# A change to a kernel

A Trainium2 kernel in raw Bass. Each change is traced through the code before it is run; then its result is given, and at the end why.

## The inputs

From the reference program:

~~~python
D_MODEL = 1024
BATCH = 1
SEQ = 1024
DEPTH = 1
CTX_LEN = 256
GRID_W = 64
MIX_W = D_MODEL
GDN_W = MIX_W // 2
SGU_W = MIX_W - GDN_W
HEAD_DIM = 128
GDN_HEADS = GDN_W // HEAD_DIM
SGU_GROUP = 128
SGU_GROUPS = SGU_W // SGU_GROUP
SGU_CHUNK = 128
DELTA_CHUNK = 64
CONV_W = 3
N_EXPERTS = 32
TOP_K = 4
D_FF = D_MODEL
SWIGLU_LIMIT = 7.0
SWIGLU_ALPHA = 1.702
MOE_BLOCK = 128
NORM_EPS = 1e-6
QKV_COLS = 3 * GDN_W
STATE_COLS = QKV_COLS + 4 * GDN_HEADS
Z_END = STATE_COLS + GDN_W
U_END = Z_END + SGU_W
PROJ_COLS = U_END + SGU_W
kernel_name = "hybrid_gdn_sgu_moe_prefix_dit"
_drawn_inputs = setup_inputs
def setup_inputs(seed: int = 0) -> dict:
    key = jax.random.key(seed)
    ks = jax.random.split(key, 24)
    D = D_MODEL
    nrm = lambda k, shape, s: jax.random.normal(k, shape, jnp.float32) * s
    dt = jnp.exp(jax.random.uniform(ks[10], (DEPTH, 2, GDN_HEADS), jnp.float32,
                                    minval=math.log(1e-3), maxval=math.log(1e-1)))
    return {
        "x": nrm(ks[0], (BATCH, SEQ, D), 1.0),
        "c": nrm(ks[1], (BATCH, D), 1.0),
        "ctx": nrm(ks[2], (BATCH, CTX_LEN, D), 1.0),
        "c_ctx": nrm(ks[3], (D,), 1.0),
        "w_ada": nrm(ks[4], (DEPTH, D, 6 * D), D ** -0.5),
        "b_ada": nrm(ks[5], (DEPTH, 6 * D), 0.02),
        "norm_g": 1.0 + nrm(ks[6], (DEPTH, 4, D), 0.05),
        "w_in": nrm(ks[7], (DEPTH, D, PROJ_COLS), D ** -0.5),
        "conv_w": nrm(ks[8], (DEPTH, CONV_W, QKV_COLS), CONV_W ** -0.5),
        "a_log": jnp.log(jax.random.uniform(ks[9], (DEPTH, 2, GDN_HEADS), jnp.float32, minval=1.0, maxval=16.0)),
        "dt_bias": dt + jnp.log(-jnp.expm1(-dt)),
        "gdn_norm_g": 1.0 + nrm(ks[11], (DEPTH, HEAD_DIM), 0.05),
        "sgu_ln_g": 1.0 + nrm(ks[12], (DEPTH, SGU_GROUPS, SGU_GROUP), 0.05),
        "sgu_ln_b": nrm(ks[13], (DEPTH, SGU_GROUPS, SGU_GROUP), 0.02),
        "sgu_w": nrm(ks[14], (DEPTH, SGU_GROUPS, SGU_CHUNK, SGU_CHUNK), SGU_CHUNK ** -0.5),
        "sgu_b": 1.0 + nrm(ks[15], (DEPTH, SGU_GROUPS, SGU_CHUNK), 0.1),
        "w_out": nrm(ks[16], (DEPTH, MIX_W, D), MIX_W ** -0.5),
        "router_w": nrm(ks[17], (DEPTH, D, N_EXPERTS), D ** -0.5),
        "router_b": nrm(ks[18], (DEPTH, N_EXPERTS), 0.01),
        "w_gu": nrm(ks[19], (DEPTH, N_EXPERTS, D, 2 * D_FF), D ** -0.5),
        "b_gu": nrm(ks[20], (DEPTH, N_EXPERTS, 2 * D_FF), 0.02),
        "w_down": nrm(ks[21], (DEPTH, N_EXPERTS, D_FF, D), D_FF ** -0.5),
        "b_down": nrm(ks[22], (DEPTH, N_EXPERTS, D), 0.02),
    }
def setup_inputs(seed=0):
    import zlib
    import numpy as np
    out = dict(_drawn_inputs(seed))
    spreads = {}
    factors = {'sgu_ln_b': 2.713, 'b_gu': 6.06, 'b_down': 8.0}
    for name, (base, spread) in spreads.items():
        noise = np.random.default_rng([zlib.crc32(name.encode()), seed]).standard_normal(out[name].shape)
        drawn = base * np.exp(spread * noise) if base else spread * noise
        out[name] = __import__('jax').numpy.asarray(drawn.astype(out[name].dtype))
    for name, factor in factors.items():
        out[name] = (out[name] * factor).astype(out[name].dtype)
    return out
~~~

## The kernel

This version passes the check below. Parts that the changes do not touch are left out, as marked.

~~~python
import concourse.bass as bass
from concourse import mybir
from concourse.alu_op_type import AluOpType as ALU
from contextlib import ExitStack
F32 = mybir.dt.float32
BF16 = mybir.dt.bfloat16
F16 = mybir.dt.float16
I32 = mybir.dt.int32
U32 = mybir.dt.uint32
ACT = mybir.ActivationFunctionType
AX = mybir.AxisListType
P = 128
D = 1024
KD = D // P
SEQ, CTX = 1024, 256
NT = SEQ // P
# ... lines 17 to 22 left out
NE, TOPK = 32, 4
# ... lines 24 to 28 left out
NADA = 6 * D // 512
# ... lines 30 to 36 left out
B = 64
MAXB = SEQ * TOPK // B + NE - 1
# ... lines 39 to 44 stand in the diff
        self.eng, self.sem, self.n, self.base = eng, sem, 0, 0
    def __call__(self, ins):
        ins.then_inc(self.sem, 1)
        self.n += 1
        self.eng.wait_ge(self.sem, self.base + self.n)
    def turn(self, t, per):
        self.start, self.per, self.before = self.n, per, self.base
# ... lines 52 to 56 left out
class Event:
    def __init__(self, sem, per):
        self.sem, self.per = sem, per
    def ahead(self, eng):
        eng.sem_inc(self.sem, self.per)
    def now(self, eng, s, j):
        eng.wait_ge(self.sem, s * self.per + (self.per + j + 1))
    def before(self, eng, s, j):
        eng.wait_ge(self.sem, s * self.per + (j + 1))
class Chain:
    def __init__(self, eng, sem, per):
        self.eng, self.sem, self.per = eng, sem, per
    def turn(self, t):
        self.t, self.n = t, 0
    def __call__(self, ins):
        ins.then_inc(self.sem, 1)
        self.n += 1
        self.eng.wait_ge(self.sem, self.t * self.per + self.n)
    def end(self):
        assert self.n == self.per, (self.n, self.per)
def reached(eng, sem, t, per, j):
    if isinstance(t, int) and t * per + j <= 0:
        return
    eng.wait_ge(sem, t * per + j)
def hybrid_block(nc, x, c, ctx_in, c_ctx, w_ada, b_ada, norm_g, w_in, conv_w, a_log, dt_bias,
# ... lines 82 to 84 left out
    with es:
        def sb(name, shape, dt=F32):
            return es.enter_context(nc.sbuf_tensor(name, shape, dt))
        def sem(name):
            return es.enter_context(nc.semaphore(name))
        W = sb("weights", [P, 6 * SLOT])
# ... lines 91 to 95 left out
        def slot(i):
            return W[:, i * SLOT:(i + 1) * SLOT]
# ... lines 98 to 102 left out
        xs = QK[:, 0:4 * D].rearrange("p (b d) -> p b d", b=4)
        junk = QK[:, 4 * D:5 * D]
        rows = QK[:, 5 * D:5 * D + 256].rearrange("p (a b) -> p a b", a=2)
        modrow = QK[:, 5 * D + 384:6 * D + 384].rearrange("p (a b) -> p a b", a=2)
        tail = QK[:, 6 * D + 384:6 * D + 384 + 5 * 512]
        wbah, wbal = (QK[:, 10 * D - 128 + 64 * i:10 * D - 64 + 64 * i].bitcast(F16).rearrange("p (k b) -> p k b", k=KD)
                      for i in range(2))
        h32 = [a.rearrange("p (k t) -> p k t", k=KD) for a in (QK[:, 9 * D - 128:10 * D - 128], QK[:, 14 * D:15 * D])]
# ... lines 111 to 133 left out
        ssq = sb("ssq", [P, 16])
        rst = sb("rst", [P, 16])
# ... lines 136 to 138 left out
        eps_c = sb("eps_c", [P, 1])
# ... lines 140 to 150 left out
        (xr, on, mixT, x1, h2, g1row, junk2, h2T, h2s) = carve(
            QK[:], [2 * D, 2 * 512, 2 * 512, 2 * D, 2 * D, D, D, 2 * D, 2 * D])
# ... lines 153 to 155 left out
        pairs = mixT, W[:, SLOT + 256:SLOT + 1280]
# ... lines 157 to 161 left out
        bgu_raw, sc2row, sh2row = carve(W[:], [2 * D, D, D])
        wo = [HT[:, i * SLOT:(i + 1) * SLOT].rearrange("p (k n) -> p k n", k=KD) for i in range(2)]
        woh, wol = ([W[:, at:at + SLOT // 2].bitcast(F16).rearrange("p (k n) -> p k n", k=KD) for at in places]
# ... lines 165 to 175 left out
        (xg, xT, gate_n, up_n, sig_n, act_n, ahl, yT, ysb) = carve(
            QK[:], [D, 512, 512, 512, 512, 512, 512, 512, D])
# ... lines 178 to 182 left out
        def chunk_at(c):
            return (W[:, c * 2048 + 1024 * i:c * 2048 + 1024 * (i + 1)].bitcast(F16) for i in range(2))
        ghi, glo = zip(*[[a.rearrange("p (b f) -> p b f", b=2) for a in chunk_at(c)] for c in range(GK)])
        dhi, dlo = zip(*[[a.rearrange("p (j n) -> p j n", j=2) for a in chunk_at(GK + c)] for c in range(DK)])
        gstage = [HT[:, i * 2048:(i + 1) * 2048] for i in range(GS)]
        dstage = [QK[:, 7168 + i * 2048:7168 + (i + 1) * 2048] for i in range(4)]
        hotB, hotS, hotE = (W[:, at:at + NT * TOPK * n // 2] for at, n in ((8192, NB), (10240, B), (14336, NB)))
        hotG = [W[:, 22528 + 1024 * i:23552 + 1024 * i] for i in range(2)]
        hotS, hotE, hotB, *hotG = (a.bitcast(F16).rearrange("p (m c) -> p m c", m=NT * TOPK)
                                   for a in (hotS, hotE, hotB, *hotG))
        work = W[:, 12288:12288 + NT * TOPK * NE]
        yin = [QK[:, 1536 + i * D:1536 + (i + 1) * D] for i in range(5)] + [W[:, 16384 + i * D:16384 + (i + 1) * D] for i in range(3)]
        lgm = W[:, 4096:4096 + NT * NE].rearrange("p (n e) -> p n e", n=NT)
        bdn = QK[0:3 * NE, 13312:13312 + D]
        bd3 = QK[0:3 * NE, 14336:14848].bitcast(F16)
        gT3 = QK[0:3 * NE, 14848:15360].bitcast(F16)
        work = work.rearrange("p (n k e) -> p n k e", n=NT, k=TOPK)
# ... lines 200 to 205 stand in the diff
        top_i = sb("top_i", [P, 8], U32)
        top_f = sb("top_f", [P, 8])
# ... lines 208 to 230 left out
        x1_d = nc.dram_tensor("x1_scratch", (SEQ, D), F32, kind="Internal").ap()
        h2_d = nc.dram_tensor("h2_scratch", (SEQ + B, 2 * D), F16, kind="Internal").ap()
        y_d = nc.dram_tensor("y_scratch", (SEQ + B, D), F32, kind="Internal").ap()
        g_d = nc.dram_tensor("decay_rows", (DIRS, NA * DIRS * H, P), F32, kind="Internal").ap()
        b_d = nc.dram_tensor("beta_rows", (NA * DIRS * H, P), F32, kind="Internal").ap()
        grows = QK[0:NA * DIRS * H, 5 * D + 384:5 * D + 640].rearrange("p (r q) -> p r q", r=DIRS)
        brows = QK[0:NA * DIRS * H, 5 * D + 640:5 * D + 768]
        zero = W[:, 20 * 512:22 * 512]
        pieces = [HT[:, i * 512:(i + 1) * 512] for i in range(20)] + [W[:, i * 512:(i + 1) * 512] for i in range(24)]
# ... lines 240 to 287 left out
        s_idle = sem("unread")
# ... lines 289 to 309 left out
        e_vn = Event(sem("new_values_ready"), 2)
        e_o = Event(sem("output_and_update_done"), 2)
# ... lines 312 to 318 stand in the diff
        s_os = sem("o_roots_ready")
        s_on = sem("o_gated")
# ... lines 321 to 350 left out
        s_dlo = sem("down_low_halves_ready")
# ... lines 352 to 355 left out
        s_gr = sem("gate_up_read")
# ... lines 357 to 359 left out
        s_ah = sem("activation_high_half_ready")
        s_al = sem("activation_low_half_ready")
        s_dn = sem("down_chunk_done")
        s_yT = sem("yT_ready")
        s_ty = sem("y_transposed")
        s_yc = sem("y_scaled_and_scatter_rows_named")
# ... lines 366 to 372 left out
        s_yin = [sem("y_start_stored"), sem("y_start_rest_stored")]
        s_x1l = sem("x1_loaded")
# ... lines 375 to 381 stand in the diff
            if r == 0:
                return s
            return s * -1 + (NC + NA - 1 if out else NC - 1)
        def deltanet(eng, turn):
            with eng.Fori(0, NC) as s:
                turn(s, False)
            with eng.Fori(NC, NA) as s:
# ... lines 389 to 394 stand in the diff
            return ps[:, 4 * r + i, :].rearrange("p (h q) -> p h q", h=H)
        block = es.enter_context(nc.Block())
# ... lines 397 to 408 left out
        def chunk(w):
            return [W[:, (2 * (w % 3) + i) * SLOT // 2:(2 * (w % 3) + i + 1) * SLOT // 2].bitcast(F16)
# ... lines 411 to 416 left out
        square = QK[:, 14 * D:15 * D].rearrange("p (b c) -> p b c", b=2)
        norm = [slot(5)[:, 0:TOK], QK[:, 14 * D - TOK:14 * D]]
# ... lines 419 to 428 left out
        E_AT, NEW_AT, N_AT = 0, NB, 2 * NB
        MINB = SEQ * TOPK // B
        FIRST, PAIR, LAST = range(2), range(2, 4), range(4, GK)
        @block.sync
        def _(sp):
# ... lines 434 to 446 left out
            def load_rows(s, out):
                for r in range(DIRS):
                    n = chunk_of(s, r, out)
                    e_qd.before(sp, s, r)
                    sp.sem_inc(s_idle, 1)
# ... lines 452 to 454 left out
                    sp.sem_inc(s_idle, 1)
# ... lines 456 to 463 left out
            sp.dma_start(y_d[SEQ:, :], zero[0:B, :]).then_inc(s_zero, 16)
# ... lines 465 to 468 left out
            for i in range(2):
                sp.dma_start(wo[i], w_out[0, :, i * 512:(i + 1) * 512].rearrange("(k p) n -> p k n", p=P)).then_inc(s_wo[i], 16)
# ... lines 471 to 495 left out
            def load_gate_up(t):
                e = table(meta, t + E_AT, NE - 1)
                for k in range(GS, GK):
                    sp.wait_ge(s_glo, t * GK + (k - GS + 1))
                    sp.sem_inc(s_idle, 1)
                    gate_up_chunk(e, k)
                sp.sem_inc(s_idle, 1)
            def load_gate_up_ahead(t):
                after = table(next_of, t, MAXB)
                with sp.If(after <= nlast):
                    e = table(meta, after + E_AT, NE - 1)
                    for k in AHEAD:
                        sp.wait_ge(s_glo, t * GK + (k + GS + 1 if k + GS < GK else k + 1))
                        sp.sem_inc(s_idle, 1)
                        gate_up_chunk(e, k)
                sp.sem_inc(s_idle, 1)
            def load_down_ahead(t):
                after = table(next_of, t, MAXB)
# ... lines 514 to 520 stand in the diff
            AHEAD = (3, 4, 0, 1, 2)
            nprev = sp.value_load(meta[0:1, N_AT:N_AT + 1], min_val=MINB - 2, max_val=MAXB - 2)
            nlast = nprev + 1
# ... lines 524 to 531 left out
            for k in range(GS, GK):
# ... lines 533 to 538 left out
            with sp.If(table(meta, 1 + NEW_AT, 1) > 0):
# ... lines 540 to 542 left out
            with sp.If(table(meta, 2 + NEW_AT, 1) > 0):
                load_gate_up(2)
                load_gate_up_ahead(2)
            with sp.Fori(1, MAXB) as t:
                with sp.If(t <= nprev):
                    with sp.If(table(meta, t + NEW_AT, 1) > 0):
                        load_down_ahead(t)
                    with sp.If(table(meta, t + 2 + NEW_AT, 1) > 0):
                        load_gate_up(t + 2)
                        load_gate_up_ahead(t + 2)
            last = table(rank_of, nlast, NE - 1)
            for i in range(GS):
                sp.wait_ge(s_gst[i], last * 32 + 32 if i + GS < GK else last * 16 + 16)
                if i < DK:
                    sp.wait_ge(s_dst[i], last * 16 + 16)
                sp.sem_inc(s_idle, 1)
# ... lines 559 to 571 stand in the diff
        def _(pool):
            link = Link(pool, s_pool)
            link(pool.memset(ident[:], 0.0))
            link(pool.memset(ones[:], 1.0))
            link(pool.memset(eps_c[:], EPS))
# ... lines 577 to 601 left out
            for n in range(NT):
                pool.wait_ge(s_var, n + 1)
                link(pool.tensor_scalar(lrs[:], mv[:, :, 1], EPS, None, ALU.add))
# ... lines 605 to 613 left out
            def turn(s, out):
                for r in range(DIRS):
# ... lines 616 to 618 left out
                    pool.sem_inc(s_idle, 1)
                    e_qd.before(pool, s, r)
                    pool.sem_inc(s_idle, 1)
# ... lines 622 to 627 left out
                for l in range(LEVELS):
                    for r in range(DIRS):
                        d = dn[r]
                        if l == 0:
                            e_A.now(pool, s, r)
                            pool.sem_inc(s_idle, 1)
                        if l >= 3:
                            e_P.now(pool, s, 2 * (l - 3) + r)
                            pool.sem_inc(s_idle, 1)
                        elif l >= 1:
                            e_P.before(pool, s, 2 * (l + LEVELS - 4) + r)
                            pool.sem_inc(s_idle, 1)
# ... lines 640 to 644 left out
                        if l == 1 and out:
                            e_D.now(pool, s, r)
                            pool.sem_inc(s_idle, 1)
                            e_o.before(pool, s, r)
                            pool.sem_inc(s_idle, 1)
# ... lines 650 to 656 left out
            def store_y_start(n):
                pool.wait_ge(s_yev, n + 1)
                pool.dma_start(y_d[n * P:(n + 1) * P, :], yin[n]).then_inc(s_yin[n // 5], 16)
# ... lines 660 to 665 left out
            link(pool.tensor_scalar(code_f, block_f, -1.0, float(NE), ALU.mult, ALU.add))
# ... lines 667 to 669 left out
            link(pool.tensor_scalar(rank_f, rank_f, -1.0, None, ALU.add))
# ... lines 671 to 674 left out
            for table, j, step in ((rank_f, 0, float(NE)), (new_f, 2, 2.0), (new_f, 1, 2.0), (new_f, 0, 2.0)):
                link(pool.tensor_scalar(code_f[:, 0:NB - 2], code_f[:, 0:NB - 2], step, None, ALU.mult))
                link(pool.tensor_tensor(code_f[:, 0:NB - 2], code_f[:, 0:NB - 2], table[:, j:NB - 2 + j], ALU.add))
            link(pool.tensor_copy(code_of[:, 0:NB - 2], code_f[:, 0:NB - 2]))
            pool.sem_inc(s_meta, 1)
            nprev = pool.value_load(meta[0:1, N_AT:N_AT + 1], min_val=MINB - 2, max_val=MAXB - 2)
            nlast = nprev + 1
            def gather(t):
                reached(pool, s_tx, t, 1, 0)
                pool.wait_ge(s_ix, t + 1)
                pool.sem_inc(s_idle, 1)
                pool.indirect_dma_start(out=xg[0:B, :], out_offset=None, in_=h2_d,
# ... lines 687 to 700 stand in the diff
            gather(1)
            gather(2)
# ... lines 703 to 707 left out
            with pool.Fori(1, MAXB) as t:
                with pool.If(t <= nprev):
                    gather(t + 3)
                    low_act(t + 1)
                    scatter(t - 1)
# ... lines 713 to 722 stand in the diff
            def load_x(i):
                src = ctx_in[0, i * P:(i + 1) * P, :] if i < NC else x[0, (i - NC) * P:(i - NC + 1) * P, :]
# ... lines 725 to 735 left out
            def square_x(i):
# ... lines 737 to 739 left out
                link(act.activation(junk, xs[:, i % 2, :], ACT.Square, accum_out=ssq[:, i:i + 1]))
                act.activation(rst[:, i:i + 1], ssq[:, i:i + 1], ACT.Sqrt, scale=1.0 / D,
                               bias=eps_c[:, 0:1]).then_inc(s_ssq, 1)
# ... lines 743 to 838 left out
            for m in range(NG - G_QKV + 1):
                c, j = m // 3 - 2, m - 6
                if m % 3 == 0 and 0 <= j < NQK:
# ... lines 842 to 846 left out
                    act.activation(norm[c % 2], ps[:, 5:8, :].rearrange("p b c -> p (b c)")[:, 0:TOK], ACT.Sqrt,
                                   bias=eps_c[:, 0:1]).then_inc(s_rt, 1)
# ... lines 849 to 913 left out
            def o_roots(n):
                for h in range(H):
                    last = act.activation(junk2[:, 0:P], o_acc[:, n, h * P:(h + 1) * P], ACT.Square,
                                          accum_out=ssq[:, h:h + 1])
# ... lines 918 to 920 left out
                act.activation(rst[:, 0:H], ssq[:, 0:H], ACT.Sqrt, scale=1.0 / P, bias=eps_c[:, 0:1]).then_inc(s_os, 1)
# ... lines 922 to 931 left out
            def high_w_out(i):
                act.wait_ge(s_wo[i], 16)
# ... lines 934 to 950 left out
            for n in range(NT):
# ... lines 952 to 955 left out
                link(act.activation(junk2, ps[:, b:b + 2, :].rearrange("p b c -> p (b c)"), ACT.Square,
                                    scale=1.0 / WSCALE, accum_out=ssq[:, 8:9]))
                act.activation(rst[:, 8:9], ssq[:, 8:9], ACT.Sqrt, scale=1.0 / D, bias=eps_c[:, 0:1]).then_inc(s_yr, 1)
                act.wait_ge(s_yr, n + 1)
                act.wait_ge(s_x1, n + 1)
                link(act.activation(junk2, x1[:, n % 2, :], ACT.Square, accum_out=ssq[:, 9:10]))
                act.activation(rst[:, 9:10], ssq[:, 9:10], ACT.Sqrt, scale=1.0 / D, bias=eps_c[:, 0:1]).then_inc(s_x1r, 1)
# ... lines 963 to 980 left out
            nprev = act.value_load(meta[0:1, N_AT:N_AT + 1], min_val=MINB - 2, max_val=MAXB - 2)
            nlast = nprev + 1
# ... lines 983 to 990 left out
            def high_gate_up(t, r, k):
                act.wait_ge(s_gst[k % GS], (r * 2 + (k // GS)) * 16 + 16 if k % GS + GS < GK else r * 16 + 16)
                reached(act, s_gu, t, GK, k + 1 - GK)
                act.activation(ghi[k], gstage[k % GS].rearrange("p (f b) -> p b f", b=2), ACT.Copy,
# ... lines 995 to 1001 stand in the diff
                with act.If(wanted):
                    for k in part:
                        high_gate_up(t, r, k)
                act.sem_inc(s_idle, 1)
            def next_down(t, wanted, r):
                with act.If(wanted):
                    for j in range(DK):
                        high_down(t, r, j)
                act.sem_inc(s_idle, 1)
            def copy_xT(t):
                act.wait_ge(s_tx, t + 1)
                reached(act, s_gu, t, GK, 0)
# ... lines 1014 to 1017 left out
            def sigmoid(t):
                act.wait_ge(s_gc, t + 1)
# ... lines 1020 to 1034 stand in the diff
                               scale=gtab[:, bass.ds(t, 1)]).then_inc(s_yc, 1)
            def copy_y_start(n):
                act.wait_ge(s_bd, n + 1)
                act.activation(yin[n], ps[:, Y0[n]:Y0[n] + 2, :].rearrange("p b c -> p (b c)"), ACT.Copy,
                               scale=rst[:, n:n + 1]).then_inc(s_yev, 1)
# ... lines 1040 to 1065 left out
            for k in range(5, GK):
                high_gate_up(0, 0, k)
# ... lines 1068 to 1080 stand in the diff
            for j in range(2, DK):
                high_down(0, 0, j)
# ... lines 1083 to 1091 left out
            with act.Fori(1, MAXB) as t:
                with act.If(t <= nprev):
                    new0, new1, new2, r1, r2 = flags_and_ranks(t)
                    act.wait_ge(s_xg, t * 16 + 48)
                    act.sem_inc(s_idle, 1)
# ... lines 1097 to 1108 left out
            scale_y(nprev)
            copy_yT(nlast)
            scale_y(nlast)
            act.wait_ge(s_g2, 1)
            act.wait_ge(s_xg, nlast * 16 + 48)
# ... lines 1114 to 1121 stand in the diff
        def _(dve):
            link = Link(dve, s_dve)
# ... lines 1124 to 1137 left out
            def mod_columns(j):
                dve.wait_ge(s_adaT, j + 1)
                link(dve.tensor_tensor(modc[:, 4 * j:4 * j + 4, :],
                                       ps[:, 2 + j % 2, 0:8].rearrange("p (a s) -> p a s", s=2),
                                       cols[:, 4 * j:4 * j + 4].unsqueeze(2).to_broadcast([P, 4, 2]), ALU.add))
                dve.sem_inc(s_mod, 1)
            def norm_x(i):
                dve.wait_ge(s_ssq, i + 1)
                link(dve.reciprocal(rst[:, i:i + 1], rst[:, i:i + 1]))
                if i >= 2:
                    dve.wait_ge(s_xT, i - 1)
                dve.tensor_scalar(xs[:, 2 + i % 2, :], xs[:, i % 2, :], rst[:, i:i + 1], None, ALU.mult).then_inc(s_xn, 1)
            norm_x(0)
            norm_x(1)
            for q in range(NADA + 1):
# ... lines 1153 to 1157 left out
                if q == 3:
                    mod_columns(3)
                    for s in range(2):
                        link(dve.scalar_tensor_tensor(scA[:, s, :], modc[:, 8:16, s], 1.0, cols[:, 48:56], ALU.add, ALU.mult))
                    dve.sem_inc(s_modA, 1)
                for i in TILES.get(q, ()):
# ... lines 1164 to 1167 left out
                    for k in range(4):
                        last = dve.tensor_scalar(h32[i % 2][:, k, :], ps[:, 4 + 2 * (i % 2), k * P:(k + 1) * P],
                                                 scA[:, s, k:k + 1], modc[:, k, s:s + 1], ALU.mult, ALU.add)
# ... lines 1171 to 1177 left out
            link(dve.scalar_tensor_tensor(sc2[:], modc[:, 32:40, 0], 1.0, cols[:, 64:72], ALU.add, ALU.mult))
# ... lines 1179 to 1182 left out
            link(dve.tensor_tensor(gdec[:], ba[:, :, 8:16], dtb[:].unsqueeze(1).to_broadcast([P, NA, 8]), ALU.add))
# ... lines 1184 to 1186 left out
            link(dve.tensor_tensor(gdec[:], gdec[:], batmp[:], ALU.add))
            link(dve.scalar_tensor_tensor(gdec[:], gdec[:], -1.0, alog[:].unsqueeze(1).to_broadcast([P, NA, 8]),
                                          ALU.mult, ALU.mult))
            def gate(n):
                dve.wait_ge(s_sg, n + 1)
                tmp = v_norm[:, n % 2, :]
                link(dve.tensor_tensor(tmp, ps[:, 6 + n % 2, :], sgu_bb, ALU.add))
                u = uT[:, :, n * P:(n + 1) * P]
                dve.tensor_tensor(u, u, tmp.rearrange("p (g q) -> p g q", g=H), ALU.mult).then_inc(s_sgf, 1)
            for n in range(NT):
# ... lines 1197 to 1215 left out
                link(dve.tensor_tensor(v_norm[:, n % 2, :], v, ln_bb, ALU.add))
# ... lines 1217 to 1221 left out
            for m in range(NG - G_QKV):
# ... lines 1223 to 1231 left out
                link(dve.scalar_tensor_tensor(yo[:, :, 1:L], xi[:, :, 0:L - 1], wc[0], yo[:, :, 1:L], ALU.mult, ALU.add))
                dve.scalar_tensor_tensor(yo[:, :, 0:L - 1], xi[:, :, 1:L], wc[2], yo[:, :, 0:L - 1],
                                         ALU.mult, ALU.add).then_inc(s_cout, 1)
# ... lines 1235 to 1256 left out
            def turn(s, out):
# ... lines 1258 to 1280 left out
                for r in range(DIRS):
                    d = dn[r]
                    e_B.now(dve, s, r)
                    dve.tensor_tensor(d["tT"], d["u"], ident[:].unsqueeze(1).to_broadcast([P, H, P]),
                                      ALU.add).then_inc(e_T.sem, 1)
# ... lines 1286 to 1291 left out
                for l in range(1, LEVELS):
                    for r in range(DIRS):
                        d = dn[r]
                        e_TP.now(dve, s, 2 * (l - 1) + r)
                        dve.tensor_tensor(d["tT"], d["tT"], bank(r, 1), ALU.add).then_inc(e_T.sem, 1)
# ... lines 1297 to 1328 left out
            def route(n):
# ... lines 1330 to 1342 left out
                link(dve.tensor_reduce(chosen[:, n, :], oneh[:, n].rearrange("p k e -> p e k"), AX.X, ALU.add))
                if n == 0:
                    dve.tensor_copy(sofar[:, 0, :], chosen[:, 0, :]).then_inc(s_ch, 1)
                else:
                    dve.tensor_tensor(sofar[:, n, :], sofar[:, n - 1, :], chosen[:, n, :], ALU.add).then_inc(s_ch, 1)
# ... lines 1348 to 1365 left out
            for n in range(NT):
# ... lines 1367 to 1370 left out
                link(dve.reciprocal(rst[:, 10:11], rst[:, 8:9]))
                if n >= 2:
                    dve.wait_ge(s_x1s[n % 2], 16 * (n // 2))
                link(dve.scalar_tensor_tensor(x1[:, n % 2, :], ps[:, b:b + 2, :].rearrange("p b c -> p (b c)"),
                                              rst[:, 10:11], g1row, ALU.mult, ALU.mult))
                dve.wait_ge(s_xr[n % 2], 16 * (n // 2 + 1))
                dve.tensor_tensor(x1[:, n % 2, :], x1[:, n % 2, :], xr[:, n % 2, :], ALU.add).then_inc(s_x1, 1)
                dve.wait_ge(s_x1r, n + 1)
                link(dve.reciprocal(rst[:, 11:12], rst[:, 9:10]))
# ... lines 1380 to 1382 left out
                link(dve.scalar_tensor_tensor(h2[:, n % 2, :], x1[:, n % 2, :], rst[:, 11:12], sc2row, ALU.mult, ALU.mult))
                dve.tensor_tensor(h2[:, n % 2, :], h2[:, n % 2, :], sh2row, ALU.add).then_inc(s_h2, 1)
# ... lines 1385 to 1395 left out
            link(dve.tensor_scalar(nbf[:], ps[0:NE, 1, 0:1], float(B - 1), None, ALU.add))
# ... lines 1397 to 1419 left out
            link(dve.tensor_scalar(meta[:, N_AT:N_AT + 1], ps[0:1, 5, 0:1], -2.0, None, ALU.add))
            dve.sem_inc(s_nb, 1)
            link(dve.tensor_reduce(denom, gates, AX.X, ALU.add))
            link(dve.reciprocal(denom, denom))
            link(dve.tensor_scalar(rst[:, 0:NT], denom, 1.0 / (GSCALE * WSCALE), None, ALU.mult))
# ... lines 1425 to 1428 left out
            link(dve.scalar_tensor_tensor(chosen, base.unsqueeze(1).to_broadcast([P, NT, NE]), float(B), chosen,
                                          ALU.mult, ALU.add))
            link(dve.tensor_tensor(work, oneh, chosen.unsqueeze(2).to_broadcast([P, NT, TOPK, NE]), ALU.mult))
            link(dve.tensor_reduce(dests, work, AX.X, ALU.add))
# ... lines 1433 to 1437 left out
            link(dve.tensor_scalar(tok1[:], tokid[:], 1.0, None, ALU.add))
# ... lines 1439 to 1458 left out
            link(dve.tensor_scalar(endp[:], tok1[0:B, 0:1], float(SEQ), None, ALU.add))
            link(dve.tensor_scalar(pad_f, pad_f, endp[:, 0:1], -1.0, ALU.mult, ALU.add))
            link(dve.tensor_tensor(slot_f, slot_f, pad_f, ALU.add))
# ... lines 1462 to 1467 left out
            def low_gate_up(r, k):
                dve.wait_ge(s_ghi, r * GK + (k + 1))
                dve.scalar_tensor_tensor(glo[k], gstage[k % GS].rearrange("p (f b) -> p b f", b=2), WSCALE, ghi[k],
                                         ALU.mult, ALU.subtract).then_inc(s_glo, 1)
            def low_down(r, j):
                dve.wait_ge(s_dhi, r * DK + (j + 1))
                dve.scalar_tensor_tensor(dlo[j], dstage[j].rearrange("p (j n) -> p j n", j=2), WSCALE, dhi[j],
                                         ALU.mult, ALU.subtract).then_inc(s_dlo, 1)
            def flag(t):
                return dve.value_load(meta[0:1, bass.ds(t + NEW_AT, 1)], min_val=0, max_val=1)
            def next_gate_up(t, wanted, r, part, old=0):
                with dve.If(wanted):
                    for k in part:
                        low_gate_up(r, k)
                if old:
                    with dve.Else():
                        dve.wait_ge(s_glo, t * GK + part[-1] + 1 - old)
                        dve.sem_inc(s_glo, old)
            def next_down(t, new, r):
                with dve.If(new > 0):
# ... lines 1488 to 1494 stand in the diff
                return dve.value_load(meta[0:1, bass.ds(t + E_AT, 1)], min_val=0, max_val=NE - 1)
            def read_gate_up(t, e):
                gate, up = (ps[:, b, :].rearrange("p (c t) -> p c t", c=8) for b in (BG, BU))
                bias = btab.rearrange("p e j -> p (e j)")
                dve.wait_ge(s_gu, t * GK + GK)
                reached(dve, s_a, t, 1, 0)
                dve.tensor_tensor(gate_n, gate, bias[:, bass.ds(e * 16, 8)].unsqueeze(2).to_broadcast([P, 8, B]), ALU.add)
                dve.tensor_tensor(up_n, up, bias[:, bass.ds(e * 16 + 8, 8)].unsqueeze(2).to_broadcast([P, 8, B]),
# ... lines 1503 to 1521 stand in the diff
            dve.tensor_scalar(gtab, ps[0:B, 7, 0:NB], 1.0 / GSCALE, None, ALU.mult).then_inc(s_gtp, 1)
            dve.wait_ge(s_meta, 2)
# ... lines 1524 to 1530 left out
            for j in range(DK):
# ... lines 1532 to 1538 left out
            with dve.Fori(1, MAXB) as t:
                with dve.If(t <= nprev):
# ... lines 1541 to 1545 left out
                    read_gate_up(t + 1, e)
                    swiglu(t + 1)
                    next_gate_up(t + 2, new2 + new0 > 1, r2, PAIR)
# ... lines 1549 to 1565 stand in the diff
            pe.wait_ge(s_const, 1)
            pe.transpose(ps[:, 0, 0:96], rows[0:96, 0, :], ident[0:96, 0:96])
            pe.transpose(ps[:, 1, 0:36], rows[0:36, 1, :], ident[0:36, 0:36]).then_inc(s_colT, 1)
# ... lines 1569 to 1810 left out
            for n in range(NT + 1):
# ... lines 1812 to 1819 left out
                for i in range(2):
                    if n < NT:
                        y = ps[:, Y_BANK[n % 2] + i, :]
                        if n == 0:
                            pe.wait_ge(s_wo[i], 16)
# ... lines 1825 to 1861 left out
            def y_start(n):
                if n < 2:
                    pe.wait_ge(s_nb, 3)
                    pe.wait_ge(s_mixe, 3)
                    pe.wait_ge(s_small, 180)
                else:
                    pe.wait_ge(s_yev, n - 1 if n < 5 else n)
                for i in range(2):
                    last = pe.matmul(ps[:, Y0[n] + i, :], gT3[:, n * P:(n + 1) * P], bd3[:, i * 512:(i + 1) * 512],
                                     start=True, stop=True)
                last.then_inc(s_bd, 1)
            for n in range(4):
                y_start(n)
            M = NT * TOPK
            for m in range(M):
                if m == 16:
                    y_start(4)
# ... lines 1879 to 1882 left out
            y_start(5)
# ... lines 1884 to 1889 left out
            nprev = pe.value_load(meta[0:1, N_AT:N_AT + 1], min_val=MINB - 2, max_val=MAXB - 2)
            nlast = nprev + 1
            def turn_x(t):
                pe.wait_ge(s_xg, t * 16 + 16)
                reached(pe, s_xc, t, 1, 0)
                pe.sem_inc(s_idle, 1)
                into = ps[:, BX, :].bitcast(F16)
                for c in range(16):
                    last = pe.transpose(into[:, c * B:(c + 1) * B], xg[0:B, c * P:(c + 1) * P], identh[0:B, 0:B])
                last.then_inc(s_tx, 1)
            def gate_up(t, k):
# ... lines 1901 to 1907 stand in the diff
                        first, end = k == 0 and f == 0, k == GK - 1
                        pe.matmul(dst, ghi[k][:, b, c], xT[:, 0, k, :], start=first, stop=False, skip_group_check=True)
# ... lines 1910 to 1922 stand in the diff
                            dst, c = ps[:, BT, d * B:(d + 1) * B], slice(d * P, (d + 1) * P)
                            first, end = f == 0 and d == 0, f == 7
                            pe.matmul(dst, dhi[j][:, i, c], ah[:, f, :], start=first, stop=False, skip_group_check=True)
# ... lines 1926 to 1934 stand in the diff
                last.then_inc(s_ty, 1)
# ... lines 1936 to 1961 stand in the diff
def kernel(**inputs):
    import numpy as _np
# ... lines 1964 to 1976 left out
~~~

## The check

Each version is built for the chip and then run in the instruction-level simulator with its race detector on. The run must end, and the outputs must be finite and agree with the reference within bounds. A version can fail by a data race, a semaphore race, a deadlock, NaN or inf, wrong values, a read of memory that it has not written, or a refusal by the build. The simulator fills memory that was never written with NaN and refuses most reads of bytes that still belong to an earlier tile.

## Change 1, to the kernel above

~~~diff
--- before.py
+++ after.py
@@ -39,6 +39,7 @@
 NB = 100
 GK, DK = 8, 4
 GS = 5
+EMPTY = 2
 SLOT = KD * 512
 class Link:
     def __init__(self, eng, sem):
@@ -200,6 +201,7 @@
         x1r = HT[:, 0:NT * D].rearrange("p (n d) -> p n d", n=NT)
         acc = QK[:, 7168:7168 + NT * D].rearrange("p (n d) -> p n d", n=NT)
         junk3, g2row = xg.bitcast(F32), ysb
+        scaled = W[:, 0:2 * D].rearrange("p (b d) -> p b d", b=2)
         mixe3 = W[:, 6144:6528].bitcast(F16).rearrange("p (n j e) -> p n j e", n=NT, j=3)
         iota = sb("iota", [P, P])
         tokid = sb("tokid", [P, NT])
@@ -312,7 +314,7 @@
         e_S = Event(sem("state_ready"), 2)
         s_ogate = sem("deltanet_done")
         s_zero = sem("zeros_ready_then_written")
-        s_wo = [sem(f"w_out_loaded{i}") for i in range(2)]
+        s_wo = [sem(f"w_out_then_second_sum_loaded{i}") for i in range(2)]
         s_xr = [sem(f"x_again_loaded{i}") for i in range(2)]
         s_rw = sem("router_inputs_loaded")
         s_g1 = sem("rows_done_then_copied")
@@ -375,7 +377,6 @@
         s_yl = [sem(f"sums_loaded{i}") for i in range(NT // 2)]
         s_accr = sem("expert_sum_roots_ready")
         s_fin = sem("result_ready")
-        s_finp = sem("odd_result_ready")
         s_out = sem("results_stored")
         s_scl = sem("expert_sum_scaled")
         def chunk_of(s, r, out):
@@ -389,6 +390,11 @@
                 turn(s, True)
         def rows_loaded(eng, s, r, i):
             eng.wait_ge(s_w[2 * r + i], s * 16 + (16 * STAGED.count(2 * r + i) + 16))
+        def sum_loaded(eng, n):
+            if n == 1:
+                eng.wait_ge(s_wo[0], 32)
+            else:
+                eng.wait_ge(s_yl[n // 2], 16)
         def spread(cols4):
             return cols4.unsqueeze(2).to_broadcast([P, H, P])
         def bank(r, i):
@@ -514,7 +520,7 @@
                 with sp.If(after <= nlast):
                     e = table(meta, after + E_AT, NE - 1)
                     for j in range(DK):
-                        sp.wait_ge(s_dlo, t * DK + (j + 1))
+                        sp.wait_ge(s_dlo, t * DK + (DK + j + 1))
                         sp.sem_inc(s_idle, 1)
                         down_chunk(e, j)
                 sp.sem_inc(s_idle, 1)
@@ -559,13 +565,15 @@
             sp.wait_ge(s_glo, nlast * GK + 2 * GK)
             for n in range(NT):
                 sp.dma_start(x1r[:, n, :], x1_d[n * P:(n + 1) * P, :]).then_inc(s_x1l, 16)
-            sp.wait_ge(s_dlo, nlast * DK + DK)
+            sp.wait_ge(s_dlo, nlast * DK + 2 * DK)
             sp.wait_ge(s_ys, nlast * 16 + 16)
-            for i in range(NT // 2):
+            sp.dma_start(acc[:, 0, :], y_d[0:P, :]).then_inc(s_yl[0], 16)
+            sp.dma_start(acc[:, 1, :], y_d[P:2 * P, :]).then_inc(s_wo[0], 16)
+            for i in range(1, NT // 2):
                 sp.dma_start(acc[:, 2 * i:2 * i + 2, :],
                              y_d[2 * i * P:(2 * i + 2) * P, :].rearrange("(n p) d -> p n d", p=P)).then_inc(s_yl[i], 16)
             for n in range(NT):
-                sp.wait_ge(s_finp if n % 2 else s_fin, n // 2 + 1)
+                sp.wait_ge(s_fin, n + 1)
                 sp.dma_start(out[0, n * P:(n + 1) * P, :], x1r[:, n, :]).then_inc(s_out, 16)
             sp.wait_ge(s_out, 16 * NT)
         @block.gpsimd
@@ -687,14 +695,15 @@
                                         in_offset=bass.IndirectOffsetOnAxis(ap=idx[:, 0:1], axis=0),
                                         bounds_check=SEQ + B - 1).then_inc(s_xg, 16)
             def scatter(t):
-                pool.wait_ge(s_yc, t + 1)
+                pool.wait_ge(s_yc, t + (EMPTY + 2))
                 pool.sem_inc(s_idle, 1)
                 pool.indirect_dma_start(out=y_d, out_offset=bass.IndirectOffsetOnAxis(ap=idx[:, 1:2], axis=0),
                                         in_=ysb[0:B, :], in_offset=None, bounds_check=SEQ + B - 1, oob_is_err=True,
                                         compute_op=ALU.add).then_inc(s_ys, 16)
             def low_act(t):
-                pool.wait_ge(s_ah, t + 1)
+                pool.wait_ge(s_ah, t + 2)
                 pool.tensor_tensor(al, act_n, ah, ALU.subtract).then_inc(s_al, 1)
+            pool.sem_inc(s_al, 1)
             gather(0)
             for n in range(NT):
                 store_y_start(n)
@@ -713,10 +722,6 @@
                     pool.sem_inc(s_idle, 1)
             scatter(nprev)
             scatter(nlast)
-            for n in range(1, NT, 2):
-                pool.wait_ge(s_scl, n // 2 + 1)
-                pool.wait_ge(s_x1l, 16 * NT)
-                pool.tensor_tensor(x1r[:, n, :], acc[:, n, :], x1r[:, n, :], ALU.add).then_inc(s_finp, 1)
         @block.scalar
         def _(act):
             link = Link(act, s_act)
@@ -995,7 +1000,7 @@
                                scale=WSCALE).then_inc(s_ghi, 1)
             def high_down(t, r, j):
                 act.wait_ge(s_dst[j], r * 16 + 16)
-                reached(act, s_dn, t, DK, j + 1 - DK)
+                reached(act, s_dn, t, DK, j + 1)
                 act.activation(dhi[j], dstage[j].rearrange("p (j n) -> p j n", j=2), ACT.Copy,
                                scale=WSCALE).then_inc(s_dhi, 1)
             def next_gate_up(t, wanted, r, part):
@@ -1020,15 +1025,15 @@
                 act.activation(sig_n, gate_n, ACT.Sigmoid, scale=ALPHA / WSCALE).then_inc(s_sig, 1)
             def high_act(t):
                 act.wait_ge(s_a, t + 1)
-                reached(act, s_dn, t, DK, 0)
+                reached(act, s_dn, t, DK, DK)
                 act.activation(ah, act_n, ACT.Copy).then_inc(s_ah, 1)
             def copy_yT(t):
-                act.wait_ge(s_dn, t * DK + DK)
-                reached(act, s_ty, t, 1, 0)
+                act.wait_ge(s_dn, t * DK + 2 * DK)
+                reached(act, s_ty, t, 1, EMPTY)
                 act.activation(yT, ps[:, BT, :].rearrange("p (c t) -> p c t", c=8), ACT.Copy,
                                scale=1.0 / WSCALE).then_inc(s_yT, 1)
             def scale_y(t):
-                act.wait_ge(s_ty, t + 1)
+                act.wait_ge(s_ty, t + (EMPTY + 1))
                 reached(act, s_ys, t, 16, 0)
                 act.activation(idx[:, 1:2], slots[:, bass.ds(t, 1)], ACT.Copy)
                 act.activation(ysb[0:B, :], ps[0:B, BY:BY + 2, :].rearrange("p b c -> p (b c)"), ACT.Copy,
@@ -1068,13 +1073,16 @@
             for i in range(2):
                 act.wait_ge(s_yin[i], 16 * (5 - 2 * i))
             act.wait_ge(s_meta, 2)
+            act.sem_inc(s_yT, EMPTY)
+            act.sem_inc(s_yc, EMPTY + 1)
+            act.sem_inc(s_ah, 1)
             new, r = flag(1), rank_before(1)
-            for j in range(2):
-                high_down(0, 0, j)
             next_gate_up(1, new > 0, r, range(4))
             copy_xT(1)
             name_rows(2)
             sigmoid(0)
+            for j in range(2):
+                high_down(0, 0, j)
             next_gate_up(1, new > 0, r, LAST)
             high_act(0)
             act.wait_ge(s_gtp, 2)
@@ -1114,8 +1122,9 @@
             act.sem_inc(s_idle, 1)
             act.wait_ge(s_ys, nlast * 16 + 16)
             act.activation(g2row, ps[:, 0:2, :].rearrange("p b c -> p (b c)"), ACT.Copy).then_inc(s_g2, 1)
+            act.activation(ssq[:, 8:9], eps_c[:, 0:1], ACT.Sqrt)
             for n in range(NT):
-                act.wait_ge(s_yl[n // 2], 16)
+                sum_loaded(act, n)
                 link(act.activation(junk3, acc[:, n, :], ACT.Square, accum_out=ssq[:, n:n + 1]))
                 act.activation(rst[:, n:n + 1], ssq[:, n:n + 1], ACT.Sqrt, scale=1.0 / D, bias=eps_c[:, 0:1]).then_inc(s_accr, 1)
         @block.vector
@@ -1488,7 +1497,7 @@
                     for j in range(DK):
                         low_down(r, j)
                 with dve.Else():
-                    dve.wait_ge(s_dlo, t * DK)
+                    dve.wait_ge(s_dlo, t * DK + DK)
                     dve.sem_inc(s_dlo, DK)
             chain = Chain(dve, s_chain, 3)
             def expert(t):
@@ -1503,19 +1512,21 @@
                                   ALU.add).then_inc(s_gr, 1)
             def swiglu(t):
                 chain.turn(t)
-                dve.wait_ge(s_gr, t + 1)
+                dve.wait_ge(s_gr, t + 2)
                 dve.tensor_scalar(gate_n, gate_n, LIMIT * WSCALE, None, ALU.min).then_inc(s_gc, 1)
                 chain(dve.tensor_scalar(up_n, up_n, LIMIT * WSCALE, -LIMIT * WSCALE, ALU.min, ALU.max))
                 dve.wait_ge(s_gc, t + 1)
                 chain(dve.scalar_tensor_tensor(up_n, up_n, WSCALE, gate_n, ALU.add, ALU.mult))
                 dve.wait_ge(s_sig, t + 1)
-                reached(dve, s_al, t, 1, 0)
+                reached(dve, s_al, t, 1, 1)
                 chain(dve.scalar_tensor_tensor(act_n, up_n, 1.0 / (WSCALE * WSCALE), sig_n, ALU.mult, ALU.mult))
                 chain.end()
                 dve.sem_inc(s_a, 1)
             dve.wait_ge(s_bgu, 19)
             nprev = dve.value_load(meta[0:1, N_AT:N_AT + 1], min_val=MINB - 2, max_val=MAXB - 2)
             nlast = nprev + 1
+            dve.sem_inc(s_gr, 1)
+            dve.sem_inc(s_dlo, DK)
             for k in range(GK):
                 low_gate_up(0, k)
             dve.wait_ge(s_gtp, 1)
@@ -1549,17 +1560,24 @@
                     next_gate_up(t + 2, new2 > 0, r2, LAST, 6)
                     next_down(t + 1, new1, r1)
                     dve.sem_inc(s_idle, 1)
+            def times_gate(n):
+                sum_loaded(dve, n)
+                if n >= 2:
+                    dve.wait_ge(s_fin, n - 1)
+                dve.tensor_tensor(scaled[:, n % 2, :], acc[:, n, :], g2row, ALU.mult).then_inc(s_scl, 1)
             dve.wait_ge(s_g2, 2)
+            dve.wait_ge(s_gr, nlast + 2)
+            dve.sem_inc(s_idle, 1)
+            dve.wait_ge(s_x1l, 16 * NT)
+            times_gate(0)
             for n in range(NT):
+                if n + 1 < NT:
+                    times_gate(n + 1)
                 dve.wait_ge(s_accr, n + 1)
                 link(dve.reciprocal(rst[:, 8 + n:9 + n], rst[:, n:n + 1]))
-                last = dve.scalar_tensor_tensor(acc[:, n, :], acc[:, n, :], rst[:, 8 + n:9 + n], g2row, ALU.mult, ALU.mult)
-                if n % 2:
-                    last.then_inc(s_scl, 1)
-                else:
-                    link(last)
-                    dve.wait_ge(s_x1l, 16 * NT)
-                    dve.tensor_tensor(x1r[:, n, :], acc[:, n, :], x1r[:, n, :], ALU.add).then_inc(s_fin, 1)
+                dve.wait_ge(s_scl, n + 1)
+                dve.scalar_tensor_tensor(x1r[:, n, :], scaled[:, n % 2, :], rst[:, 8 + n:9 + n], x1r[:, n, :], ALU.mult,
+                                         ALU.add).then_inc(s_fin, 1)
         @block.tensor
         def _(pe):
             pe.wait_ge(s_small, 80)
@@ -1901,7 +1919,7 @@
                 pe.wait_ge(s_glo, t * GK + (k + 1))
                 if k == 0:
                     pe.wait_ge(s_xc, t + 1)
-                    reached(pe, s_gr, t, 1, 0)
+                    reached(pe, s_gr, t, 1, 1)
                 for b, bk in enumerate((BG, BU)):
                     for f in range(8):
                         dst, c = ps[:, bk, f * B:(f + 1) * B], slice(f * P, (f + 1) * P)
@@ -1910,13 +1928,13 @@
                         pe.matmul(dst, ghi[k][:, b, c], xT[:, 1, k, :], start=False, stop=False, skip_group_check=True)
                         last = pe.matmul(dst, glo[k][:, b, c], xT[:, 0, k, :], start=False, stop=end, skip_group_check=True)
                 last.then_inc(s_gu, 1)
-            def down(t):
-                reached(pe, s_yT, t, 1, 0)
+            def down(t1):
+                pe.wait_ge(s_yT, t1 + (EMPTY - 1))
                 for j in range(DK):
-                    pe.wait_ge(s_dlo, t * DK + (j + 1))
+                    pe.wait_ge(s_dlo, t1 * DK + (j + 1))
                     if j == 0:
-                        pe.wait_ge(s_ah, t + 1)
-                        pe.wait_ge(s_al, t + 1)
+                        pe.wait_ge(s_ah, t1 + 1)
+                        pe.wait_ge(s_al, t1 + 1)
                     for i in range(2):
                         f = 2 * j + i
                         for d in range(8):
@@ -1926,9 +1944,9 @@
                             pe.matmul(dst, dhi[j][:, i, c], al[:, f, :], start=False, stop=False, skip_group_check=True)
                             last = pe.matmul(dst, dlo[j][:, i, c], ah[:, f, :], start=False, stop=end, skip_group_check=True)
                     last.then_inc(s_dn, 1)
-            def turn_y(t):
-                pe.wait_ge(s_yT, t + 1)
-                reached(pe, s_yc, t, 1, 0)
+            def turn_y(t2):
+                pe.wait_ge(s_yT, t2 + 1)
+                pe.wait_ge(s_yc, t2 + 1)
                 pe.sem_inc(s_idle, 1)
                 for d in range(8):
                     last = pe.transpose(ps[0:B, BY + d // 4, (d % 4) * P:(d % 4 + 1) * P], yT[:, d, :], ident[:])
@@ -1936,26 +1954,21 @@
             pe.wait_ge(s_yev, 4)
             turn_x(0)
             y_start(6)
-            for k in range(GK):
-                gate_up(0, k)
-                if k == 1:
-                    y_start(7)
-            turn_x(1)
-            for k in range(GK):
-                gate_up(1, k)
-            turn_x(2)
-            down(0)
-            with pe.Fori(1, MAXB) as t:
-                with pe.If(t <= nprev):
+            y_start(7)
+            pe.sem_inc(s_dn, DK)
+            pe.sem_inc(s_ty, 1)
+            with pe.Fori(0, MAXB) as t:
+                with pe.If(t <= nlast):
                     for k in range(GK):
-                        gate_up(t + 1, k)
-                    turn_x(t + 2)
-                    turn_y(t - 1)
-                    down(t)
-            turn_y(nprev)
-            down(nlast)
-            turn_y(nlast)
-            pe.wait_ge(s_gr, nlast + 1)
+                        gate_up(t, k)
+                    turn_x(t + 1)
+                    with pe.If(t > 0):
+                        turn_y(t)
+                        down(t)
+            turn_y(nlast + 1)
+            down(nlast + 1)
+            turn_y(nlast + 2)
+            pe.wait_ge(s_gr, nlast + 2)
             spread_row(0, lambda k: gvec[:, 1, k:k + 1]).then_inc(s_g2, 1)
 _INS = ["x", "c", "ctx", "c_ctx", "w_ada", "b_ada", "norm_g", "w_in", "conv_w", "a_log", "dt_bias", "gdn_norm_g",
         "sgu_ln_g", "sgu_ln_b", "sgu_w", "sgu_b", "w_out", "router_w", "router_b", "w_gu", "b_gu", "w_down", "b_down"]
~~~

### Trace

1. Hunks in diff order:
 - `EMPTY = 2`; `scaled = W[:, 0:2 * D]`; `s_wo` renamed; `s_finp` dropped; `sum_loaded` added.
 - SP: `s_dlo` waits raised by DK; `acc[:, 0]` and `acc[:, 1]` loaded apart, on `s_yl[0]` and `s_wo[0]`; stores wait on `s_fin` alone.
 - Pool: `scatter` and `low_act` thresholds raised, `sem_inc(s_al, 1)` added, odd-row final adds removed.
 - ACT: `s_dn`, `s_ty` thresholds raised; incs of `s_yT`, `s_yc`, `s_ah`; `high_down(0,0,0..1)` moved later; a Sqrt into `ssq[:, 8:9]`.
 - DVE: `s_gr`, `s_dlo`, `s_al` raised with starting incs; new tail with `times_gate`.
 - PE: `y_start(7)` before `gate_up`; `s_dn` +4, `s_ty` +1; one loop from 0; `down` and `turn_y` take shifted indices.

2. Loop order on PE. Old: gate_up(0), turn_x(1), gate_up(1), turn_x(2), down(0), then trips t=1..nprev of gate_up(t+1), turn_x(t+2), turn_y(t-1), down(t). New trip 0: gate_up(0), turn_x(1). New trip 1: gate_up(1), turn_x(2), `turn_y(1)`, `down(1)`. With block = t1-1 for `down` and t2-2 for `turn_y`, trip 1 is a dummy turn of block -1, then down of block 0. Trip 2 is gate_up(2), turn_x(3), block 0 turned, block 1 down, which is old trip 1. The last trip nlast equals old trip nprev, and the tail handles nprev and nlast. nlast is at most MAXB-1, inside `Fori(0, MAXB)`. Only the dummy is new.

3. `s_dn`: start 4, `down` of block b brings it to 4(b+1)+4. `copy_yT(t)` waits 4t+8, block t done. `high_act(t)` waits 4t+4, block t-1 done. `high_down(t, r, j)` waits 4t+j+1, chunk j of block t-1 done. At t=0 it waits j+1, met by PE's +4, issued before any gate_up. The counts agree.

4. `s_dlo`: start 4. PE for block b waits `t1 * DK + (j + 1)` = 4(b+1)+j+1, the low half of that block. The Else path waits 4t+4, all earlier blocks. SP waits 4t+4+j+1 and finally 4·nlast+8. All carry the same +4.

5. `s_yT`, `s_ty`, `s_yc`. `s_yT` starts at 2 and copy_yT(b) makes it b+3. Down of block b waits t1+1 = b+2, so copy b-1 is done; turn of block b waits t2+1 = b+3. `s_ty` starts at 1, the dummy makes 2, block b makes b+3; `scale_y(t)` waits t+3 and `copy_yT(t)` waits t+2. `s_yc` starts at 3, scale_y(b) makes b+4; turn of block b waits b+3, `scatter(t)` waits t+4. These agree, and the dummy's waits of 2 and 2 are met by the starting values.

6. `s_ah` and `s_al` start at 1. `low_act(t)` waits t+2, `down` waits t1+1 = b+2 on both, and `swiglu(t)` waits `s_al` at t+1, low_act of t-1. `s_gr` starts at 1; gate_up(t) waits t+1, swiglu(t) waits t+2, PE's end waits nlast+2. Trip 0 with a register t now waits for 1, which DVE gives before its first `low_gate_up`. Each starting inc comes from the engine that makes the later ones, so no threshold can be met by a second engine's count.

7. Does the dummy read unwritten bytes? `yT` is QK[4096:4608] by the carve sums (1024 + 6·512). `yin[2]` is QK[3584:4608], all 128 partitions, written by `copy_y_start(2)`. PE waited `s_yev` 4 before `turn_x(0)`, so that write is complete and finite. The DMA that stores it only reads. The next writer, `copy_yT(0)`, waits `s_ty` 2, which the dummy's last transpose raises. The read closes.

8. Does the dummy overwrite a bank someone still reads? It writes `ps[0:B, BY:BY+2]`. Start sums: ACT raises `s_yT` only after `s_yin` reaches 80 and 48, so all eight copies are complete and stored. The gtab read of bank 7 does not meet the dummy, which writes banks 4 and 5; the old order after it went through ACT's `wait_ge(s_gtp, 2)`, which now follows the incs. However, the dummy follows gate_up(1), whose k=0 waits `s_gr` 2. That value is raised by DVE's read_gate_up(0), placed after the gtab `tensor_scalar`. The Trainium skill's PSUM page states the VectorE queue is strict FIFO, and `read_gate_up` already covers its `gate` read by an inc on the next DVE instruction. The dummy's result is replaced by block 0's turn before `scale_y(0)` passes its wait of 3.

9. `y_start(7)` earlier: it waits `s_yev` 7, so ACT must reach copy 6 without gate_up(0). `high_gate_up(0, 0, k)` has a non-positive `s_gu` threshold and is skipped, and `copy_xT(0)` needs only turn_x(0), already issued. No cycle shows. Its banks cannot be BG or BU, since the old code wrote it in mid-accumulation. Whether they include BX, and where copy_xT(0) sits, stand in left-out lines; the old `s_xc` wait ahead of it is gone, which leaves a small doubt.

10. ACT reorder: sigmoid(0) now precedes high_down(0,0,0..1). sigmoid(0) needs `s_gc`, thus gate_up(0) and DVE's first read. In the old order high_down 2 and 3 already followed sigmoid(0), so DVE's loop over all DK low_downs must come after that swiglu step. SP's load for LAST likewise could not be waiting on low_down 2 and 3. No deadlock follows.

11. Loads at the tail: `s_wo[0]` is 16 from w_out and 32 after the new load; `sum_loaded` waits 32 for n=1. The earlier 16 was consumed long before. `s_yl[0]` has one load, 16. `acc` overlays `dstage`, whose last read is covered by `s_dlo` at 4·nlast+8.

12. DVE tail, n=0: times_gate(0), times_gate(1), reciprocal, wait `s_scl` 1, final op, `s_fin` 1. n=1: times_gate(2) waits `s_fin` 1, so slot 0 is free. n=6: times_gate(7) waits 6, raised by row 5. n=7: `s_scl` 8, `s_fin` 8. No wait is on a later instruction. The value is acc·g2·rinv + x1r, the same formula, with one tensor scalar column and two SBUF tensors. `acc` is now only read, so ACT's Square and DVE may overlap. `scaled` covers ghi[0] and glo[0]; `s_g2` 2 follows PE's last matmul and `s_gr` nlast+2 follows the last read_gate_up. `g2row` is complete at `s_g2` 2, x1r at `s_x1l` 128. SP's store waits n+1.

13. The Sqrt into `ssq[:, 8:9]` touches a column that the last loop, columns 0 to 7, does not use; eps_c is long written. The removed Pool adds take `s_finp` and the old `s_scl` waits with them; no printed line still needs these.

14. Weighing: every shifted count agrees at first, middle and last trip. The riskiest access is the dummy turn into BY, closed by ACT's `s_yin` waits; its read is closed by `pe.wait_ge(s_yev, 4)`. The residual doubt is the unseen bank of `y_start(7)`. The forecast is a pass.

Verdict before the run: it passes the check (chance of passing: 85 in 100).

### Result

The version passed the check. It also gave the right result on a Trainium2 chip.

## Why change 1 passed

A near version produced NaN or inf:

~~~text
NonfiniteError: weights has 262 nan elements, 1.59912109375%
~~~

From that version to this one:

~~~diff
--- before.py
+++ after.py
@@ -1956,4 +1956,6 @@
             y_start(6)
             y_start(7)
+            pe.sem_inc(s_dn, DK)
+            pe.sem_inc(s_ty, 1)
             with pe.Fori(0, MAXB) as t:
                 with pe.If(t <= nlast):
@@ -1961,6 +1963,7 @@
                         gate_up(t, k)
                     turn_x(t + 1)
-                    turn_y(t)
-                    down(t)
+                    with pe.If(t > 0):
+                        turn_y(t)
+                        down(t)
             turn_y(nlast + 1)
             down(nlast + 1)
~~~

The place most likely to break was trip 0 of PE's merged loop, where no block is ready for `down`. The line that keeps it right is `with pe.If(t > 0):`.

In the near version `down(0)` ran there. Its waits are `s_yT` 0 + (2 − 1) = 1, `s_dlo` 1 to 4, `s_ah` 1 and `s_al` 1. The starting incs of 2, 4, 1 and 1 meet them all. `high_down(0, 0, j)` waits `s_dn` at j + 1, so ACT could fill `dhi` only after this dummy had used it.

`dhi[0]` is W[16384:17408] read as fp16, the same bytes as `yin[5]`, written as fp32. The message fits: 262 is 1.5991% of 16,384 = 128·128, one weight tile such as `dhi[j][:, i, c]`. About 1/32 of the low fp16 halves of fp32 words decode as NaN or inf, so about 1/64 of the tile, 256 elements. The message does not name the tile, but `dhi[0][:, 0, 0:128]` is the first weight that `down(0)` reads.

Skipping `turn_y(0)` and `down(0)` also drops their increments, which `pe.sem_inc(s_dn, DK)` and `pe.sem_inc(s_ty, 1)` restore. The rule comes from the code: where a starting increment lets a matmul read an operand before its data is ready, the bytes there must be written and finite and the result go unused, or that matmul must be skipped. The remaining dummy `turn_y(1)` reads finite `yin[2]` bytes.

The trace in hindsight. The forecast was right. Steps 2 and 3 decided it: trip 0 holds only gate_up(0) and turn_x(1), and PE's +4 lets `high_down(0, 0, j)` run at j + 1. Step 7 closes the dummy's other read: `yT` is QK[4096:4608], inside `yin[2]` at QK[3584:4608]. The trace never tests what an unguarded `down` would read, which is the near version's fault.

Steps 8, 9 and 10 lean on left-out lines: where read_gate_up(0) stands, the banks of `y_start(7)`, and DVE's loop of low_downs. The pass shows no collision or deadlock there on this input, and the chip run gave the right result.

To carry over. When a prologue is folded into a loop with starting semaphore increments, list for each empty turn which operands it reads and what bytes they hold under that dtype; if a turn is skipped, check that its increments are given elsewhere.
